# A change to a kernel

A Trainium2 kernel in raw Bass. Each change is traced through the code before it is run; then its result is given, and at the end why.

## The inputs

From the reference program:

~~~python
D_MODEL = 1024
BATCH = 1
SEQ = 512
DEPTH = 1
MEM_LEN = 256
ATT_HEADS = 16
ATT_KV_HEADS = 4
ATT_HEAD_DIM = 64
WINDOW = 128
HG_HEADS = 8
HG_DK = 128
HG_DV = D_MODEL // HG_HEADS
HG_CHUNK = 64
X_HEADS = 4
X_HEAD_DIM = D_MODEL // X_HEADS
N_GROUPS = 4
EXPERTS_PER_GROUP = 8
N_EXPERTS = N_GROUPS * EXPERTS_PER_GROUP
TOP_K = 2
EXPERT_FF = 512
EPS = 1e-6
NEG_BIG = -1e30
F_FLOOR = 1e-30
ATT_Q = ATT_HEADS * ATT_HEAD_DIM
ATT_KV = ATT_KV_HEADS * ATT_HEAD_DIM
HG_K = HG_HEADS * HG_DK
HG_V = HG_HEADS * HG_DV
IN_WIDTHS = (ATT_Q, ATT_KV, ATT_KV, HG_K, HG_K, HG_V, HG_V, D_MODEL, D_MODEL)
P_IN = ATT_Q + 2 * ATT_KV + 2 * HG_K + 2 * HG_V + 2 * D_MODEL
kernel_name = "hybrid_swa_sink_hgrn2_gated_merge_hier_moe"
_drawn_inputs = setup_inputs
def setup_inputs(seed: int = 0) -> dict:
    key = jax.random.key(seed)
    ks = jax.random.split(key, 20)
    n = jax.random.normal
    D = D_MODEL
    return {
        "x": n(ks[0], (BATCH, SEQ, D), jnp.float32),
        "mem": n(ks[1], (BATCH, MEM_LEN, D), jnp.float32),
        "mix_norm": 1.0 + 0.05 * n(ks[2], (DEPTH, D), jnp.float32),
        "w_in": n(ks[3], (DEPTH, D, P_IN), jnp.float32) * D ** -0.5,
        "b_in": 0.02 * n(ks[4], (DEPTH, P_IN), jnp.float32),
        "attn_sinks": 0.5 * n(ks[5], (DEPTH, ATT_HEADS), jnp.float32),
        "hg_lb_logits": 0.5 * n(ks[6], (DEPTH, HG_K), jnp.float32),
        "hg_out_norm": 1.0 + 0.05 * n(ks[7], (DEPTH, HG_DV), jnp.float32),
        "w_out": n(ks[8], (DEPTH, D, D), jnp.float32) * D ** -0.5,
        "cross_norm": 1.0 + 0.05 * n(ks[9], (DEPTH, D), jnp.float32),
        "mem_norm": 1.0 + 0.05 * n(ks[10], (D,), jnp.float32),
        "w_cq": n(ks[11], (DEPTH, D, D), jnp.float32) * D ** -0.5,
        "w_ckv": n(ks[12], (DEPTH, D, 2 * D), jnp.float32) * D ** -0.5,
        "w_co": n(ks[13], (DEPTH, D, D), jnp.float32) * D ** -0.5,
        "ffn_norm": 1.0 + 0.05 * n(ks[14], (DEPTH, D), jnp.float32),
        "w_router": n(ks[15], (DEPTH, D, N_GROUPS + N_EXPERTS), jnp.float32) * D ** -0.5,
        "b_router": 0.01 * n(ks[16], (DEPTH, N_GROUPS + N_EXPERTS), jnp.float32),
        "w_gate_up": n(ks[17], (DEPTH, N_EXPERTS, D, 2 * EXPERT_FF), jnp.float32) * D ** -0.5,
        "w_down": n(ks[18], (DEPTH, N_EXPERTS, EXPERT_FF, D), jnp.float32) * EXPERT_FF ** -0.5,
        "final_norm": 1.0 + 0.05 * n(ks[19], (D,), jnp.float32),
    }
def setup_inputs(seed=0):
    import zlib
    import numpy as np
    out = dict(_drawn_inputs(seed))
    spreads = {}
    factors = {'attn_sinks': 8.0,
     'cross_norm': 3.005,
     'mem_norm': 2.872,
     'ffn_norm': 2.717,
     'b_router': 6.891}
    for name, (base, spread) in spreads.items():
        noise = np.random.default_rng([zlib.crc32(name.encode()), seed]).standard_normal(out[name].shape)
        drawn = base * np.exp(spread * noise) if base else spread * noise
        out[name] = __import__('jax').numpy.asarray(drawn.astype(out[name].dtype))
    for name, factor in factors.items():
        out[name] = (out[name] * factor).astype(out[name].dtype)
    return out
~~~

## The kernel

This version passes the check below. Parts that the changes do not touch are left out, as marked.

~~~python
import numpy as np
import concourse.bass as bass
from concourse import mybir
from concourse.alu_op_type import AluOpType as ALU
from contextlib import ExitStack
F32 = mybir.dt.float32
BF16 = mybir.dt.bfloat16
I32 = mybir.dt.int32
U32 = mybir.dt.uint32
ACT = mybir.ActivationFunctionType
AX = mybir.AxisListType
P = 128
SEQ, D, MEM = 512, 1024, 256
NT, MT, KC = SEQ // P, MEM // P, D // P
HEADS, KVH, HD = 16, 4, 64
# ... lines 16 to 20 left out
ATT_SCALE, X_SCALE = HD ** -0.5, XD ** -0.5
C_QA, C_KA, C_VA, C_QH, C_FH, C_IH, C_OG, C_GA, C_GH = 0, 1024, 1280, 1536, 2560, 3584, 4608, 5632, 6656
# ... lines 23 to 35 left out
HALF_K, HALF_T = KC // 2, SEQ // 2
class Steps:
    def __init__(self, eng, sem, turn=0, per=0):
        self.eng, self.sem, self.base, self.per, self.n = eng, sem, turn * per, per, 0
# ... lines 40 to 44 left out
    def link(self, ins):
        self.did(ins)
        self.sync()
    def close(self):
        assert self.n == self.per, f"{self.n} steps in a turn, not {self.per}"
class Order:
    def __init__(self, eng):
        self.eng, self.last = eng, None
    def ended(self, sem, value):
        self.last = (sem, value)
# ... lines 55 to 58 left out
def build_kernel(nc, x, mem, x_turned, mem_turned, columns_in, w_in, b_in, attn_sinks, w_out, w_cq, w_ckv, w_co, ffn_norm,
                 w_router, b_router, w_gate_up, w_down, final_norm, out):
    with ExitStack() as whole:
        def sb(name, shape, dt=F32, ctx=whole):
            return ctx.enter_context(nc.sbuf_tensor(name, shape, dt))
        psum = [whole.enter_context(nc.psum_tensor(f"bank{i}", [P, 512], F32)) for i in range(8)]
        ident = sb("ident", [P, P])
        ones = sb("ones", [P, P])
# ... lines 67 to 72 left out
        cols = sb("cols", [P, 101])
        bias_in, g_mix, g_mem, g_cross, g_ffn, lb_in, gn_hg = (
            cols[:, a:b] for a, b in ((0, 60), (60, 68), (68, 76), (76, 84), (84, 92), (92, 100), (100, 101)))
        mem_r = sb("mem_r", [P, MT])
# ... lines 77 to 85 left out
        k_mem, v_mem = memory_views(kv_rows)
        h_rows = kv_rows
        ring_flat = sb("ring", [P, 4, D])
        ring = ring_flat[:].rearrange("p b (k f) -> p b k f", f=P)
        weights_landed = {n: [whole.enter_context(nc.semaphore(f"{n}_landed{i}")) for i in range(WB)]
                          for n in ("gate_up_lo", "gate_up_hi", "down")}
        ring_landed = [whole.enter_context(nc.semaphore(f"ring_landed{q}")) for q in range(4)]
        mem_home, k_home = (nc.dram_tensor(n, (P, KC, MEM), F32, kind="Internal").ap() for n in ("mem_home", "k_home"))
# ... lines 94 to 100 left out
        h_mix = sb("h_mix", [P, KC, SEQ], ctx=front_scope)
        mean_v = sb("mean_v", [P, P], ctx=front_scope)
        h_sums = sb("h_sums", [P, 4, HALF_K, HALF_T], ctx=front_scope)
# ... lines 104 to 106 left out
        k_dup = flat_0[2][:, 0:KVH * SEQ].rearrange("p (h t) -> p h t", t=SEQ)
        v_kv = flat_0[2][:, KVH * SEQ:KVH * SEQ + NT * KVH * HD].rearrange("p (n f) -> p n f", n=NT)
# ... lines 109 to 115 left out
        weights = [weights_0, weights_1, weights_2]
        cross_phase(nc, psum, locals())
        expert_phase(nc, psum, locals())
def memory_views(kv):
    return kv[:, 0:2].rearrange("p t d -> p (t d)").rearrange("p (k t) -> p k t", t=MEM), kv[:, 2:4]
# ... lines 121 to 125 left out
def columns(w, n, first=0):
    return w[first // P + n]
def token_quarters(h):
    return [[h[:, a * HALF_K:(a + 1) * HALF_K, b * HALF_T:(b + 1) * HALF_T] for b in range(2)] for a in range(2)]
def setup_phase(nc, psum, v):
    g = v
    with ExitStack() as ctx:
        def sb(name, shape, dt=F32):
            return ctx.enter_context(nc.sbuf_tensor(name, shape, dt))
        def sem(name):
            return ctx.enter_context(nc.semaphore(name))
        x_t = sb("x_first", [P, KC, SEQ])
        k_mem, h_mix, ring = g["k_mem"], g["h_mix"], g["ring"]
        mem_t = sb("mem_t", [P, KC, MEM])
        x_rows = g["x_rows"]
        mem_rows = sb("mem_rows", [P, MT, D])
        squares = sb("squares", [P, D])
        diag = sb("diag", [P, NT, P])
        rstd = sb("rstd", [P, SEQ])
        mem_rstd = sb("mem_rstd", [P, MEM])
        ss, ln, r, a = (sb(n, [P, MT + NT]) for n in ("ss_0", "ln_0", "r_0", "a_0"))
        v_bias = sb("v_bias", [P, KVH * HD])
        sinks = sb("sinks", [P, HEADS])
        lb_e = sb("lb_e", [P, NJ])
# ... lines 150 to 157 stand in the diff
        lb_exp, steps, h_done, h_summed = sem("lb_exp"), sem("setup_steps"), sem("h_mix_set"), sem("h_summed")
        mm_done, evac = sem("block_mm"), sem("block_read")
        ident, ones = g["ident"], g["ones"]
        mem_cols, x_cols = slice(0, MT), slice(MT, MT + NT)
        block = ctx.enter_context(nc.Block())
        wide_loads = [(sinks[:], g["attn_sinks"][0].partition_broadcast(P)),
                      (v_bias[:], g["b_in"][0, C_VA:C_QH].partition_broadcast(P)),
# ... lines 165 to 170 stand in the diff
                src = columns(g["w_ckv"], n) if n < KC else columns(g["w_in"], n - KC, C_KA)
# ... lines 172 to 189 stand in the diff
            cols = (C_FH, C_QH, C_IH, C_QA, C_OG, C_GA, C_GH)
            for q in (0, 1, 4, 6, 2, 3, 5):
                c = cols[q]
                sp.dma_start(g["slot_at"][q], columns(g["w_in"], 0, c)).then_inc(g["win_landed"][q], 16)
            sp.wait_ge(evac, KC)
            sp.dma_start(g["k_home"], k_mem).then_inc(mem_spilled, 16)
# ... lines 196 to 207 stand in the diff
                    if before + t:
                        act.wait_ge(squared, before + t)
                    c = cols.start + t
                    act.activation(squares[:], rows[:, t], ACT.Square, scale=D ** -0.5,
                                   accum_out=ss[:, c:c + 1]).then_inc(squared, 1)
                act.wait_ge(squared, before + n)
                act.activation(ln[:, cols], ss[:, cols], ACT.Ln, bias=g["eps"][:, 0:1]).then_inc(rooted, 1)
                act.wait_ge(rooted, 1 if before == 0 else 3)
                act.activation(r[:, cols], ln[:, cols], ACT.Exp, scale=-0.5).then_inc(rooted, 1)
            act.wait_ge(mem_landed, 16)
            root(mem_rows, MT, mem_cols, 0)
            act.wait_ge(steps, 1)
# ... lines 220 to 225 stand in the diff
            for t, c in ((ident, 0.0), (ones, 1.0), (g["mean_d"], 1.0 / D), (g["eps"], EPS), (g["tri"], 1.0),
                         (g["swa_mask"], 0.0), (g["level_mask"], 1.0), (g["chunk_keep"], 1.0)):
                st.did(pool.memset(t[:] if t is not g["chunk_keep"] else t, c))
            st.sync()
            st.did(pool.affine_select(out=ident[:], in_=ident[:], compare_op=ALU.not_equal, fill=1.0, base=0,
                                      pattern=[[-1, P]], channel_multiplier=1))
            st.did(pool.affine_select(out=g["tri"][:], in_=g["tri"][:], compare_op=ALU.is_gt, fill=0.0, base=0,
                                      pattern=[[1, P]], channel_multiplier=-1))
            m = g["swa_mask"]
            st.did(pool.affine_select(out=m[:], in_=m[:], compare_op=ALU.is_ge, fill=NEG, base=P,
# ... lines 236 to 256 left out
            quarter = token_quarters(h_mix)
            t_1, t_2, t_3, t_4 = (g["h_sums"][:, i] for i in range(4))
            pool.wait_ge(h_done, KC)
            pool.tensor_tensor(t_1, quarter[0][1], quarter[0][0], ALU.subtract).then_inc(h_summed, 1)
            pool.tensor_tensor(t_3, quarter[1][1], quarter[0][1], ALU.subtract).then_inc(h_summed, 1)
            pool.wait_ge(h_summed, 1)
            pool.tensor_tensor(t_2, quarter[1][1], t_1, ALU.subtract).then_inc(h_summed, 1)
            pool.wait_ge(h_summed, 3)
            pool.tensor_tensor(t_4, quarter[1][0], t_2, ALU.subtract).then_inc(h_summed, 1)
            pool.wait_ge(h_summed, 4)
        @block.tensor
# ... lines 268 to 293 stand in the diff
                memory_keys(n)
            for n in range(KC, BLOCKS):
                weights_in(n)
                for t in range(1 if n < KC + 2 else NT):
                    for k in range(KC):
                        if n == KC:
# ... lines 300 to 314 stand in the diff
                for t in range(tiles):
# ... lines 316 to 328 stand in the diff
            st.link(dve.tensor_tensor(lb[:], lb_e[:], lb_e[:], ALU.subtract))
            pk, b = g["pack"], g["bias_in"]
            for c, col in enumerate((C_FH, C_QH, C_OG, C_GA, C_GH)):
                st.did(dve.tensor_scalar(pk[:, :, c], b[:, col // P:col // P + NJ], -1.0, None, ALU.mult))
            for c, col in enumerate((C_QH, C_QA, C_OG)):
# ... lines 334 to 373 stand in the diff
    with ExitStack() as ctx:
        def sb(name, shape, dt=F32, c=ctx):
            return c.enter_context(nc.sbuf_tensor(name, shape, dt))
        mix = g["mix"]
        with ExitStack() as inner:
            def t2(name, shape=(P, SEQ)):
                return [sb(f"{name}{i}", list(shape), c=inner) for i in range(2)]
            def sem(name):
                return inner.enter_context(nc.semaphore(name))
            ring = g["slot_at"]
# ... lines 384 to 386 left out
            kcur, vcur = t2("kcur"), t2("vcur", (P, NT, HD))
# ... lines 388 to 402 left out
            mem_t = g["h_sums"][:, 1:3].rearrange("p i k t -> p (i k t)").rearrange("p (k t) -> p k t", t=MEM)
# ... lines 404 to 408 left out
            h_mix = g["h_mix"]
# ... lines 410 to 423 left out
            sinke, mst, diag, ost, om, osqd, rst, fin = (sem("sink_exp"), sem("mixer_steps"), sem("diag_mm"),
# ... lines 425 to 432 left out
            tiles = [(u, n, half) for u in range(2) for n in range(NT) for half in range(2) if n or half]
# ... lines 434 to 443 left out
            quarter = token_quarters(h_mix)
# ... lines 445 to 448 left out
            cols = (C_FH, C_QH, C_IH, C_QA, C_OG, C_GA, C_GH)
# ... lines 450 to 457 left out
            def _(sp):
# ... lines 459 to 463 left out
                for n in range(5):
                    sp.dma_start(g["y_dram"][n * part_rows:(n + 1) * part_rows, :].rearrange("(p a) d -> p (a d)", p=P),
                                 h_mix[:, 0:6].rearrange("p k t -> p (k t)")).then_inc(y_defined, 16)
                with sp.Fori(1, NJ) as j:
                    for q in FREED:
                        src = g["w_in"][bass.ds(sp.snap(cols[q] // P + j), 1)].rearrange("o p k f -> (o p) k f")
                        freed(j, q)
                        sp.dma_start(ring[q], src).then_inc(landed[q], 16)
                def values_in(n):
                    sp.dma_start(ring[n % NB], columns(g["w_ckv"], KC + n)).then_inc(landed[n % NB], 16)
# ... lines 474 to 477 left out
                sp.dma_start(mem_t, g["mem_home"]).then_inc(mem_back, 16)
# ... lines 479 to 482 left out
                for q in range(4):
                    sp.dma_start(g["ring"][:, q], columns(g["w_out"], q)).then_inc(g["ring_landed"][q], 16)
# ... lines 485 to 487 left out
                sp.dma_start(g["k_mem"], g["k_home"]).then_inc(k_back, 16)
# ... lines 489 to 491 left out
            def _(pool):
                def sums_of(t, par, pos):
                    a, b = (ring[q] for q in PAIRS_OF[pos])
                    n = 3 * t + pos
                    s_1, s_2, s_4 = w_sums[(par + pos) % 2]
                    low, high = slice(0, HALF_K), slice(HALF_K, KC)
# ... lines 498 to 509 left out
                def join(t, par, pos, i):
                    first, second = both(par, pos)
                    half, part, read = ((first[:, 0:HALF_T], parts[0], 2), (second[:, HALF_T:], parts[2], 5),
                                        (second[:, 0:HALF_T], parts[1], 6))[i]
                    pool.wait_ge(taken, ITEMS * t + PAIR_AT[pos] + read)
                    pool.tensor_tensor(half, half, part, ALU.add).then_inc(joined, 1)
# ... lines 516 to 563 left out
            def _(pe):
# ... lines 565 to 569 left out
                def product(t, par, pos, i):
                    a, b = (ring[q] for q in PAIRS_OF[pos])
                    s_1, s_2, s_4 = w_sums[(par + pos) % 2]
                    high = slice(HALF_K, KC)
# ... lines 574 to 582 left out
                    for k in range(HALF_K):
                        mm = pe.matmul(bank[:, 0:HALF_T], w[:, k], h[:, k], start=(fresh and k == 0),
                                       stop=(k == HALF_K - 1), skip_group_check=True)
                    mm.then_inc(items, 1)
                def values(t):
                    pe.wait_ge(landed[2], 16 * t + 16)
                    bank = before(t, VALUE_AT)
                    for tt in range(NT):
                        cs = slice(tt * P, (tt + 1) * P)
                        for k in range(KC):
                            mm = pe.matmul(bank[:, cs], h_mix[:, k, cs], ring[2][:, k], start=(k == 0), stop=(k == KC - 1))
# ... lines 594 to 622 left out
                def first_block():
                    pe.wait_ge(g["ring_landed"][0], 16 * 4)
                    pe.wait_ge(fin, 1 + HALF_K)
                    bank = before(NJ, NB + 1)
                    for k in range(HALF_K):
                        pe.matmul(bank[:], g["ring"][:, 0, k], mix[:, k], start=(k == 0), stop=False)
                def memory_values(n):
# ... lines 630 to 634 left out
                    for tt in range(MT):
                        for k in range(KC):
                            mm = pe.matmul(bank[:, tt * P:(tt + 1) * P], mem_t[:, k, tt * P:(tt + 1) * P],
                                           ring[q][:, k], start=(k == 0), stop=(k == KC - 1))
# ... lines 639 to 657 left out
                def transposes(first, last):
                    for i in range(first, last):
                        u, n, half = tiles[i]
                        bank = (SA, SB_)[i // 4 % 2]
                        src = sc[:, u, n, P * half:P * half + P]
                        mm = pe.transpose(bank[:, i % 4 * P:(i % 4 + 1) * P], src, ident[:])
                    mm.then_inc(ptr, 1)
                def piece(q, m, mp):
                    if q == 0:
# ... lines 667 to 671 left out
                        for u, n in units:
                            bank, c, w = score_at(u, n)
                            rows = slice(u * HD, (u + 1) * HD)
# ... lines 675 to 678 left out
                        for c in range(NT):
                            for u in range(2):
                                own = slice(c * P + u * 64, c * P + u * 64 + 64)
                                mm = pe.matmul(MX0[u * 64:(u + 1) * 64, c * 64:(c + 1) * 64], kh[mp][:, own],
                                               qh[mp][:, own], start=True, stop=True)
                        mm.then_inc(diag, 1)
# ... lines 685 to 713 left out
                    if q == 6:
# ... lines 715 to 717 left out
                        for c in range(NT):
                            cs = slice(c * P, (c + 1) * P)
# ... lines 720 to 725 left out
                        for n in range(NT):
                            for half in ((0, 1) if n else (1,)):
                                for u in range(2):
                                    mm = pe.matmul(MX1[u * HD:(u + 1) * HD, n * P:(n + 1) * P],
                                                   vcur[mp][:, n - 1 + half], pt[:, tile_no[u, n, half]],
                                                   start=(half == 0 or n == 0), stop=(half == 1), skip_group_check=True)
# ... lines 732 to 736 left out
            def _(act):
                act.preload_act_table_set(LN_EXP_SET)
                def head_now(t, par, kv):
                    act.activation(now[par][:], g["pack"][:, t, :], ACT.Copy).then_inc(cur, 1)
                    act.activation(kcur[par][:], g["k_dup"][:, kv, :], ACT.Copy).then_inc(k_cur, 1)
                def later(t):
                    return not (isinstance(t, int) and t == 0)
                def read(t, par, pos, i):
                    first, second = both(par, pos)
                    at = ITEMS * t + PAIR_AT[pos] + i
                    n = 3 * t + pos
                    low, high = slice(0, HALF_T), slice(HALF_T, SEQ)
                    dst, of = ((parts[0], None), (first[:, low], 0), (parts[1], None), (second[:, high], 1), (parts[2], None),
                               (second[:, low], 1), (first[:, high], 0))[i]
# ... lines 751 to 765 left out
                    if c is None:
                        act.activation(dst, bank, ACT.Copy).then_inc(taken, 1)
                    else:
                        if (pos, i) == (0, 3):
                            act.wait_ge(cur, t + 1)
                        act.activation(dst, bank, ACT.Identity, bias=now[par][:, c:c + 1]).then_inc(taken, 1)
                def gate(t, par, pos, of, dst, c):
                    src = both(par, pos)[of]
                    act.wait_ge(joined, 3 * (3 * t + pos) + (1 if of == 0 else 3))
                    act.wait_ge(taken, ITEMS * t + PAIR_AT[pos] + 7)
                    if c is None:
                        act.activation(dst, src, ACT.Exp, scale=-1.0).then_inc(exps, 1)
                    else:
                        act.wait_ge(cur, t + 1)
                        act.activation(dst, src, ACT.Exp, bias=now[par][:, c:c + 1], scale=-1.0).then_inc(exps, 1)
                def turn(t, par, m, kv, kvn):
# ... lines 782 to 835 left out
                    act.activation(vcur[par][:], g["v_kv"][:, :, bass.ds(kv * HD, HD)], ACT.Copy).then_inc(v_cur, 1)
# ... lines 837 to 842 left out
                def memory_rows(n):
                    act.wait_ge(items, ITEMS * NJ + ITEMS + n + 1)
                    act.wait_ge(proj_done, NJ)
                    for t in range(MT):
# ... lines 847 to 849 left out
                def decay(i, m, src):
                    act.wait_ge(dif, 8 * m + i + 1)
                    act.activation(src[:], src[:], ACT.Exp).then_inc(exd, 1)
# ... lines 853 to 862 left out
                def row_exps(m, mp, first, last):
                    for u, n in units[first:last]:
                        w = slice(P if n == 0 else 0, 2 * P)
                        act.activation(sc[:, u, n, w], sc[:, u, n, w], ACT.Exp, bias=negm[:, u, n:n + 1],
                                       accum_out=rs[:, u, n:n + 1]).then_inc(pex, 1)
                def scaled(m, mp, u):
                    if u == 0:
                        act.wait_ge(den_set, m + 1)
                    for n in range(NT):
                        w = slice(P if n == 0 else 0, 2 * P)
# ... lines 873 to 882 left out
                def levels_out(m, mp):
                    act.wait_ge(lev, 7 * m + 2)
                    act.wait_ge(ke_r, 2 * m + 1)
                    first = AL0[:, 0:256].rearrange("p (c t) -> p c t", t=64)
                    second = AL0[:, 256:384].rearrange("p (c t) -> p c t", t=32)
                    act.activation(aa[0:64, :, 64:128], first[0:64], ACT.Copy).then_inc(acc, 1)
# ... lines 889 to 899 left out
            def _(dve):
# ... lines 901 to 998 left out
                def add(l, m, mst_, n):
# ... lines 1000 to 1008 left out
                    for i in range(l, l + n):
# ... lines 1010 to 1012 left out
                        for u in range(2):
                            rows = slice(u * 64, (u + 1) * 64)
# ... lines 1015 to 1019 left out
                def piece(q, m, mp, k):
                    order.wait()
                    if q == 0:
                        dve.wait_ge(qk, m + 1)
                        dve.wait_ge(diag, m + 1)
                        for u in range(2):
                            own = slice(u * 64, (u + 1) * 64)
# ... lines 1027 to 1085 left out
def cross_phase(nc, psum, g):
# ... lines 1087 to 1089 left out
    with ExitStack() as ctx:
        def sb(name, shape, dt=F32):
            return ctx.enter_context(nc.sbuf_tensor(name, shape, dt))
        def sem(name):
            return ctx.enter_context(nc.semaphore(name))
        def over(tile, width):
            return tile[:].rearrange("p k f -> p (k f)").rearrange("p (k t) -> p k t", t=width)
        x_t = sb("x_t", [P, KC, SEQ])
        h_rows, k_mem, v_mem, ring, x_rows = g["h_rows"], g["k_mem"], g["v_mem"], g["ring"], g["x_rows"]
        W1, W2 = g["weights"][1], g["weights"][2]
        W0 = g["weights"][0]
# ... lines 1101 to 1103 left out
        w_sums = [[spare[:, 12 * i + HALF_K * n:12 * i + HALF_K * (n + 1)] for n in range(3)] for i in range(2)]
        sq = o_x
        sc = [over(W2[0], MEM)[:, NT * i:NT * (i + 1)] for i in range(2)]
        pt = [over(W2[0], SEQ)[:, 2 * MT + MT * i:2 * MT + MT * (i + 1)] for i in range(2)]
# ... lines 1108 to 1124 left out
        landed = g["ring_landed"]
        mm_done, evac = sem("c_block_mm"), sem("c_block_read")
# ... lines 1127 to 1143 left out
        both = ln[:, 0:NT * NE].rearrange("p (t e) -> p t e", e=NE)
# ... lines 1145 to 1149 left out
        def _(sp):
            def weights(pair):
                sp.wait_ge(mm_done, items_of(pair - 2))
                for n in (2 * pair, 2 * pair + 1):
                    src = columns((g["w_out"], g["w_cq"], g["w_co"])[n // KC], n % KC)
                    sp.dma_start(ring[:, n % 4], src).then_inc(landed[n % 4], 16)
            for pair in range(2, 6):
                weights(pair)
            load_chunk(sp, g, 0, 0, "gate_up_lo")
            for pair in range(6, 8):
                weights(pair)
            load_chunk(sp, g, 1, 1, "down")
            for pair in range(8, 10):
                weights(pair)
# ... lines 1164 to 1166 left out
            for pair in range(10, 12):
                weights(pair)
            load_chunk(sp, g, 2, 2, "gate_up_lo")
            sp.wait_ge(mm_done, items_of(3 * PAIRS - 1))
# ... lines 1171 to 1177 left out
        def _(pool):
            pool.iota(rev[:], [[-1, EPG]], base=EPG, channel_multiplier=0,
                      allow_small_or_imprecise_dtypes=True).then_inc(consts, 1)
            def sums_of(pair):
                a, b = ring[:, 2 * pair % 4], ring[:, (2 * pair + 1) % 4]
# ... lines 1183 to 1185 left out
                if pair >= 2:
                    pool.wait_ge(mm_done, items_of(pair - 2))
# ... lines 1188 to 1212 left out
        def _(pe):
            def block_in(n):
                pe.wait_ge(landed[n % 4], 16 * (3 + n // 4 + 1))
            def bank_of(item):
                if item >= 2:
                    pe.wait_ge(evac, item - 1)
# ... lines 1219 to 1227 left out
            def whole(block, act, order=range(KC), ready=None):
                block_in(block)
                bank_of(first_item(block // 2) + block % 2)
                whole_ks(block, act, range(KC), 0, KC - 1, order, ready).then_inc(mm_done, 1)
            def product(pair, act, i):
# ... lines 1233 to 1253 left out
                mm.then_inc(mm_done, 1)
# ... lines 1255 to 1257 left out
            def head_scores(h):
                pe.wait_ge(evac, items_of(PAIRS + h))
# ... lines 1260 to 1267 left out
            def turn_probs(h):
                pe.wait_ge(normed, h + 1)
                for m in range(MT):
                    if h:
                        pe.wait_ge(rows, MT * h - MT + m + 1)
# ... lines 1273 to 1276 left out
            def values(h):
                pe.wait_ge(rows, MT * (h + 1))
# ... lines 1279 to 1287 left out
            def route_rows(i):
                n = TURNED[i]
                pe.wait_ge(evac, items_of(2 * PAIRS + n // 2) - (1 if n >= 2 and n % 2 else 0))
                if i == 0:
# ... lines 1292 to 1294 left out
                    pe.wait_ge(rows, MT * XH)
# ... lines 1296 to 1305 left out
            whole_ks(0, mix, range(HALF_K, KC), 0, KC - 1).then_inc(mm_done, 1)
# ... lines 1307 to 1334 left out
            first, second = 2 * KC, 2 * KC + 1
# ... lines 1336 to 1349 left out
            whole_ks(first, o_x, late, 0, KC - 1).then_inc(mm_done, 1)
            whole_ks(second, o_x, late, 0, KC - 1).then_inc(mm_done, 1)
# ... lines 1352 to 1374 left out
        def _(act):
            act.preload_act_table_set(LN_EXP_SET)
            act.dma_start(x_t[:], g["x_turned"]).then_inc(x_back, 16)
            act.dma_start(w_r[:], g["w_router"][0].rearrange("(k p) f -> p k f", p=P)).then_inc(w_r_landed, 16)
            act.dma_start(gf_row[:], g["ffn_norm"][0].partition_broadcast(P)).then_inc(gf_landed, 16)
            for i, k in enumerate(TURNED):
                act.wait_ge(evac, k + 1 if k < 2 else first_item(k // 2) + (6 if k % 2 else 7))
                act.activation(hg[:, k], x_t[:, k], ACT.Copy, scale=g["g_cross"][:, k:k + 1]).then_inc(hg_set, 1)
                act.activation(sq[:, k], x_t[:, k], ACT.Square).then_inc(squared, 1)
# ... lines 1384 to 1388 left out
            for h in range(XH):
                act.wait_ge(maxed, h + 1)
                if h >= 2:
                    act.wait_ge(turned, MT * (h - 1))
# ... lines 1393 to 1396 left out
                def rows_of(h):
                    for m in range(MT):
                        act.wait_ge(turned, MT * h + m + 1)
# ... lines 1400 to 1428 left out
        def _(dve):
            def whole_out(block, k, dst, add):
                item = first_item(block // 2) + block % 2
                dve.wait_ge(mm_done, item + 1)
                if add:
                    dve.tensor_tensor(dst[:, k], dst[:, k], psum[item % 2][:], ALU.add).then_inc(evac, 1)
                else:
                    dve.tensor_copy(dst[:, k], psum[item % 2][:]).then_inc(evac, 1)
            def products_out(pair, dst, add, first=0, last=7):
                k = 2 * pair % KC
                low, high = slice(0, HALF_T), slice(HALF_T, SEQ)
                for i in range(first, last):
                    block, half, again = ((0, low, None), (0, low, 0), (1, low, None), (1, high, None), (1, high, 3),
                                          (1, low, 2), (0, high, None))[i]
                    item = first_item(pair) + i
                    dve.wait_ge(mm_done, item + 1)
                    here, bank = dst[:, k + block, half], psum[item % 2][:, 0:HALF_T]
                    if again is not None:
                        dve.wait_ge(evac, first_item(pair) + again + 1)
                    if add or again is not None:
                        dve.tensor_tensor(here, here, bank, ALU.add).then_inc(evac, 1)
                    else:
                        dve.tensor_copy(here, bank).then_inc(evac, 1)
# ... lines 1452 to 1495 left out
            dve.wait_ge(hg_set, HALF_K)
# ... lines 1497 to 1617 left out
CHUNKS = {"gate_up_lo": ("w_gate_up", 0, 0), "gate_up_hi": ("w_gate_up", 1, 1), "down": ("w_down", None, 2)}
def load_chunk(eng, g, e, w, name):
    source, half, at = CHUNKS[name]
    dst = g["weights"][w][at][:]
    if half is None:
        src = g[source][0].rearrange("e (u p c) f -> e p u (c f)", u=2, c=2)[bass.ds(e, 1)].rearrange("o p u f -> (o p) u f")
        dst = dst.rearrange("p (u c) f -> p u (c f)", u=2)
    else:
        src = g[source][0].rearrange("e (h p c) f -> e h p (c f)", h=2, c=4)[bass.ds(e, 1), half].rearrange("o p f -> (o p) f")
        dst = dst.rearrange("p c f -> p (c f)")
    eng.dma_start(dst, src).then_inc(g["weights_landed"][name][w], 16)
# ... lines 1629 to 1633 left out
def expert_phase(nc, psum, g):
# ... lines 1635 to 1639 left out
    with ExitStack() as ctx:
        def sb(name, shape, dt=F32, c=ctx):
            return c.enter_context(nc.sbuf_tensor(name, shape, dt))
        def sem(name, c=ctx):
            return c.enter_context(nc.semaphore(name))
        weights = g["weights"]
# ... lines 1646 to 1680 left out
        def gather(pe, q, bank, whole=False):
# ... lines 1682 to 1710 left out
        def down(pe, q, w, bank, swapped=False):
            for f in range(FC):
                half, c = divmod(f, 2)
# ... lines 1714 to 1722 left out
        with ExitStack() as inner:
# ... lines 1724 to 1768 left out
            def tensor_main(pe):
# ... lines 1770 to 1801 left out
                def turn(e, q, w, i, j):
                    pe.wait_ge(gath_got, e + 1)
                    after(pe, hid, e - 1)
                    first = isinstance(e, int) and e == 0
# ... lines 1806 to 2107 left out
def finish_phase(nc, psum, g, v, ctx):
    x_rows, eps, R = g["h_rows"], g["eps"], g["routing"]
    y_dram, y_stored = v["y_dram"], v["stored"]
    def sb(name, shape, dt=F32):
        return ctx.enter_context(nc.sbuf_tensor(name, shape, dt))
    def sem(name):
        return ctx.enter_context(nc.semaphore(name))
# ... lines 2115 to 2121 left out
        sem(n) for n in ("g_landed", "sq_done", "fin_done", "out_stored", "pe_summed"))
# ... lines 2123 to 2174 left out
    def vector_last(dve):
        k = Steps(dve, v["table_steps"], 1, v["TABLE"] + 1 + NT)
        dve.wait_ge(g_landed, 16)
        for t in range(NT):
# ... lines 2179 to 2181 left out
            for n, bank in enumerate(sum_banks(t)):
                half = slice(n * 512, (n + 1) * 512)
# ... lines 2184 to 2226 left out
~~~

## The check

Each version is built for the chip and then run in the instruction-level simulator with its race detector on. The run must end, and the outputs must be finite and agree with the reference within bounds. A version can fail by a data race, a semaphore race, a deadlock, NaN or inf, wrong values, a read of memory that it has not written, or a refusal by the build. The simulator fills memory that was never written with NaN and refuses most reads of bytes that still belong to an earlier tile.

## Change 1, to the kernel above

~~~diff
--- before.py
+++ after.py
@@ -150,8 +150,10 @@
         lb = sb("lb", [P, NJ])
         g_mix, g_mem, lb_in = g["g_mix"], g["g_mem"], g["lb_in"]
         x_landed, x_t_landed, mem_landed = sem("x_landed"), sem("x_turned_landed"), sem("mem_landed")
-        mem_t_landed = [sem(f"mem_turned_landed{i}") for i in range(2)]
-        cols_landed, wide_landed = sem("columns_landed"), sem("wide_rows_landed")
+        MEM_PARTS = (slice(0, 2), slice(2, 4), slice(4, KC))
+        mem_t_landed = [sem(f"mem_turned_landed{i}") for i in range(len(MEM_PARTS))]
+        first_landed = sem("first_half_landed")
+        small_landed = sem("columns_and_wide_rows_landed")
         const, mem_spilled = sem("const"), sem("mem_spilled")
         mem_got = sem("mem_got")
         squared, rooted, spread, spread_mm = sem("squared"), sem("rooted"), sem("diag_set"), sem("rstd_spread")
@@ -165,6 +167,7 @@
                       (g["router_b"][:], g["b_router"][0].partition_broadcast(P)),
                       (g["i_bias"], g["b_in"][0, C_IH:C_OG].partition_broadcast(P))]
         BLOCKS = KC + 4
+        BANKS = 6
         @block.sync
         def _(sp):
             def weights(n):
@@ -172,18 +175,22 @@
                 if n >= 4:
                     sp.wait_ge(mm_done, n - 3)
                 sp.dma_start(ring[:, n % 4], src).then_inc(g["ring_landed"][n % 4], 16)
-            def memory(half):
-                ks = slice(half * HALF_K, (half + 1) * HALF_K)
-                sp.dma_start(mem_t[:, ks], g["mem_turned"][:, ks]).then_inc(mem_t_landed[half], 16)
+            def memory(part):
+                ks = MEM_PARTS[part]
+                sp.dma_start(mem_t[:, ks], g["mem_turned"][:, ks]).then_inc(mem_t_landed[part], 16)
+            first = columns(g["w_ckv"], 0)
             memory(0)
-            weights(0)
+            sp.dma_start(ring[:, 0, 0:HALF_K], first[:, 0:HALF_K]).then_inc(first_landed, 16)
             memory(1)
+            sp.dma_start(ring[:, 0, HALF_K:KC], first[:, HALF_K:KC]).then_inc(g["ring_landed"][0], 16)
+            memory(2)
             for n in range(1, 4):
                 weights(n)
+            weights(4)
             sp.dma_start(x_rows[:], g["x"][0].rearrange("(n p) d -> p n d", p=P)).then_inc(x_landed, 16)
-            weights(4)
+            weights(5)
             sp.dma_start(x_t[:], g["x_turned"]).then_inc(x_t_landed, 16)
-            for n in range(5, BLOCKS):
+            for n in range(6, BLOCKS):
                 weights(n)
             sp.wait_ge(mem_got, KC)
             sp.dma_start(g["mem_home"], mem_t[:]).then_inc(mem_spilled, 16)
@@ -196,12 +203,10 @@
             sp.wait_ge(mem_spilled, 32)
         @block.scalar
         def _(act):
-            act.dma_start(g["cols"][:], g["columns_in"]).then_inc(cols_landed, 16)
+            act.dma_start(g["cols"][:], g["columns_in"]).then_inc(small_landed, 16)
             act.preload_act_table_set(LN_EXP_SET)
-            act.wait_ge(mem_t_landed[0], 16)
+            act.wait_ge(mem_t_landed[1], 16)
             act.dma_start(mem_rows[:], g["mem"][0].rearrange("(n p) d -> p n d", p=P)).then_inc(mem_landed, 16)
-            for dst, src in wide_loads:
-                act.dma_start(dst, src).then_inc(wide_landed, 16)
             act.wait_ge(const, 8)
             def root(rows, n, cols, before):
                 for t in range(n):
@@ -220,6 +225,8 @@
             act.activation(lb_e[:], lb_e[:], ACT.Exp).then_inc(lb_exp, 1)
             act.wait_ge(x_landed, 16)
             root(x_rows, NT, x_cols, MT)
+            for dst, src in wide_loads:
+                act.dma_start(dst, src).then_inc(small_landed, 16)
         @block.gpsimd
         def _(pool):
             st = Steps(pool, const)
@@ -268,26 +275,30 @@
         def _(pe):
             def weights_in(n):
                 pe.wait_ge(g["ring_landed"][n % 4], 16 * (n // 4 + 1))
-                if n >= 4:
-                    pe.wait_ge(evac, n - 3)
+                if n >= BANKS:
+                    pe.wait_ge(evac, n - BANKS + 1)
             def memory_keys(n):
-                weights_in(n)
+                if n:
+                    weights_in(n)
+                else:
+                    pe.wait_ge(first_landed, 16)
                 for k in range(KC):
                     if n == 0:
                         pe.wait_ge(mem_got, k + 1)
-                    mm = pe.matmul(psum[n % 4][:, 0:MEM], ring[:, n % 4, k], mem_t[:, k], start=(k == 0),
-                                   stop=(k == KC - 1))
+                        if k == HALF_K:
+                            weights_in(0)
+                    mm = pe.matmul(psum[n % BANKS][:, 0:MEM], ring[:, n % 4, k], mem_t[:, k], start=(k == 0), stop=(k == KC - 1))
                 mm.then_inc(mm_done, 1)
             def spread_rstd(tiles, value):
                 pe.wait_ge(spread, value)
                 for t in range(tiles):
-                    mm = pe.matmul(psum[6][:, t * P:(t + 1) * P], ones[:], diag[:, t], start=True, stop=True)
+                    mm = pe.matmul(psum[5 + value][:, t * P:(t + 1) * P], ones[:], diag[:, t], start=True, stop=True)
                 mm.then_inc(spread_mm, 1)
             pe.wait_ge(const, 9)
-            for n in range(3):
+            for n in range(4):
                 memory_keys(n)
             spread_rstd(MT, 1)
-            for n in range(3, 6):
+            for n in range(4, 6):
                 memory_keys(n)
             spread_rstd(NT, 2)
             for n in range(6, KC):
@@ -300,15 +311,15 @@
                             pe.wait_ge(h_done, k + 1)
                         ends = dict(start=(k == 0), stop=(k == KC - 1))
                         if n < KC + 2:
-                            mm = pe.matmul(psum[n % 4][:], ring[:, n % 4, k], h_mix[:, k], **ends)
+                            mm = pe.matmul(psum[n % BANKS][:], ring[:, n % 4, k], h_mix[:, k], **ends)
                         else:
-                            mm = pe.matmul(psum[n % 4][:, t * P:(t + 1) * P], h_mix[:, k, t * P:(t + 1) * P],
+                            mm = pe.matmul(psum[n % BANKS][:, t * P:(t + 1) * P], h_mix[:, k, t * P:(t + 1) * P],
                                            ring[:, n % 4, k], **ends)
                 mm.then_inc(mm_done, 1)
         @block.vector
         def _(dve):
             st = Steps(dve, steps)
-            dve.wait_ge(cols_landed, 16)
+            dve.wait_ge(small_landed, 16)
             def root(tiles, cols, first):
                 dve.wait_ge(rooted, 2 if first == 0 else 4)
                 newton(dve, st, r[:, cols], a[:, cols], ss[:, cols], g["eps"][:, 0:1])
@@ -316,13 +327,29 @@
                     last = dve.tensor_scalar(diag[:, t], ident[:], r[:, first + t:first + t + 1], None, ALU.mult)
                 last.then_inc(spread, 1)
             for k in range(KC):
-                if k % HALF_K == 0:
-                    dve.wait_ge(mem_t_landed[k // HALF_K], 16)
+                if k in (0, 2, 4):
+                    dve.wait_ge(mem_t_landed[k // 2], 16)
                 dve.tensor_scalar(mem_t[:, k], mem_t[:, k], g_mem[:, k:k + 1], None, ALU.mult).then_inc(mem_got, 1)
             st.link(dve.tensor_tensor(lb_e[:], lb_in[:], lb_in[:], ALU.subtract))
             dve.wait_ge(const, 9)
             root(MT, mem_cols, 0)
             dve.tensor_copy(g["mem_r"][:], r[:, mem_cols]).then_inc(mem_got, 1)
+            def keys_out(n):
+                dve.wait_ge(mm_done, n + 1)
+                dve.tensor_tensor(k_mem[:, n, :], psum[n % BANKS][:, 0:MEM], mem_rstd[:], ALU.mult).then_inc(evac, 1)
+            dve.wait_ge(spread_mm, 1)
+            st.link(dve.tensor_scalar(mem_rstd[:], psum[6][:, 0:MEM], 1.0, None, ALU.mult))
+            for n in range(4):
+                keys_out(n)
+            root(NT, x_cols, MT)
+            dve.wait_ge(spread_mm, 2)
+            st.link(dve.tensor_scalar(rstd[:], psum[7][:], 1.0, None, ALU.mult))
+            dve.wait_ge(x_t_landed, 16)
+            for k in range(KC):
+                dve.scalar_tensor_tensor(h_mix[:, k], x_t[:, k], g_mix[:, k:k + 1], rstd[:], ALU.mult,
+                                         ALU.mult).then_inc(h_done, 1)
+            for n in range(4, KC):
+                keys_out(n)
             dve.wait_ge(lb_exp, 1)
             st.link(dve.reciprocal(lb[:], lb_e[:]))
             st.link(dve.tensor_tensor(lb_e[:], lb_e[:], lb[:], ALU.mult))
@@ -334,40 +361,22 @@
                 st.did(dve.tensor_copy(pk[:, :, 5 + c], b[:, col // P:col // P + NJ]))
             st.did(dve.tensor_copy(pk[:, :, 8], lb[:]))
             st.did(dve.tensor_scalar(pk[:, :, 9], lb[:], -1.0, 1.0, ALU.mult, ALU.add))
-            dve.wait_ge(wide_landed, 16 * len(wide_loads))
+            dve.wait_ge(small_landed, 16 + 16 * len(wide_loads))
             st.did(dve.tensor_copy(pk[:, :, 10:12], sinks[:].rearrange("p (j u) -> p j u", u=2)))
-            def keys_out(n):
-                dve.wait_ge(mm_done, n + 1)
-                dve.tensor_tensor(k_mem[:, n, :], psum[n % 4][:, 0:MEM], mem_rstd[:], ALU.mult).then_inc(evac, 1)
-            dve.wait_ge(spread_mm, 1)
-            st.link(dve.tensor_scalar(mem_rstd[:], psum[6][:, 0:MEM], 1.0, None, ALU.mult))
-            for n in range(3):
-                keys_out(n)
-            root(NT, x_cols, MT)
-            for n in range(3, 6):
-                keys_out(n)
-            dve.wait_ge(spread_mm, 2)
-            st.link(dve.tensor_scalar(rstd[:], psum[6][:], 1.0, None, ALU.mult))
-            dve.wait_ge(x_t_landed, 16)
-            for k in range(KC):
-                dve.scalar_tensor_tensor(h_mix[:, k], x_t[:, k], g_mix[:, k:k + 1], rstd[:], ALU.mult,
-                                         ALU.mult).then_inc(h_done, 1)
-            for n in range(6, KC):
-                keys_out(n)
             for q in range(2):
                 n = KC + q
                 dve.wait_ge(mm_done, n + 1)
                 for u in range(2):
                     src = slice(u * HD, (u + 1) * HD)
                     for half in range(2):
-                        last = dve.tensor_scalar(g["k_dup"][half * HD:(half + 1) * HD, 2 * q + u], psum[n % 4][src, :],
+                        last = dve.tensor_scalar(g["k_dup"][half * HD:(half + 1) * HD, 2 * q + u], psum[n % BANKS][src, :],
                                                  b[src, C_KA // P + q:C_KA // P + q + 1], None, ALU.add)
                 last.then_inc(evac, 1)
             for q in range(2):
                 n = KC + 2 + q
                 dve.wait_ge(mm_done, n + 1)
                 c = q * P
-                dve.tensor_tensor(g["v_kv"][:, :, c:c + P], psum[n % 4][:].rearrange("p (t f) -> p t f", f=P),
+                dve.tensor_tensor(g["v_kv"][:, :, c:c + P], psum[n % BANKS][:].rearrange("p (t f) -> p t f", f=P),
                                   v_bias[:, c:c + P].unsqueeze(1).broadcast_to([P, NT, P]), ALU.add).then_inc(evac, 1)
 def mixer_phase(nc, psum, g):
     ident, eps = g["ident"], g["eps"]
~~~

### Trace

1. The hunks in order.
- Semaphores: `mem_t_landed` grows to three, for parts k 0:2, 2:4 and 4:8. `first_landed` is new. `cols_landed` and `wide_landed` merge into `small_landed`.
- `BANKS = 6` is new.
- SP: block 0 loads in two halves, on `first_landed` and `ring_landed[0]`. `weights(4)` moves before `x_rows`, `weights(5)` before `x_t`.
- ACT: the `cols` load increments `small_landed`. `mem_rows` waits on `mem_t_landed[1]`. The wide loads move to the end of the ACT block and increment `small_landed`.
- PE: the bank is `n % 6` and the evac wait is `n - 5`. The spreads go to banks 6 and 7. The order is keys 0-3, spread 1, keys 4-5, spread 2, keys 6-7.
- DVE: waits on `small_landed` at 16 and at `16 + 16 * len(wide_loads)`. Keys, `root(NT, x_cols, MT)` and `h_mix` move ahead of the `lb` and `pack` work. Banks become `n % 6` and `psum[7]`.

2. Can `dve.wait_ge(small_landed, 16)` be met by a wide load instead of the `cols` load? The printed `wide_loads` has four entries (sinks, `v_bias`, `router_b`, `i_bias`), so five DMAs increment by 16, to 80 in total. The Trainium skill, "DMA: Bandwidth & Descriptors", warns that two DMAs in flight on one semaphore can fill each other's count, and that completion is not FIFO per issuing engine. Issue order on ACT therefore orders nothing, and a chain through waits is needed.
- The wide loads are issued after `act.wait_ge(steps, 1)` in ACT's stream.
- `steps` is the semaphore of `st = Steps(dve, steps)`, so DVE instructions increment it.
- The first DVE line after `Steps` is `dve.wait_ge(small_landed, 16)`. Every `st` instruction follows it, the first being `st.link(dve.tensor_tensor(lb_e[:], lb_in[:], lb_in[:], ALU.subtract))`.
- So `steps >= 1` implies that the wait at 16 has passed, and at that moment only the `cols` DMA had been issued on this semaphore.
- The bodies of `did` and `sync` are left out.
The wide increments are ordered behind the first wait by `act.wait_ge(steps, 1)`.

3. The second wait, at 80, is the full count of all five DMAs, so only all of them meet it. Can it block? ACT reaches the wide loads after `root(x_rows, NT, x_cols, MT)`, which needs `x_landed` and ACT's own semaphores. DVE's wait at 80 is not upstream of those. The printed readers `sinks` (pack copy) and `v_bias` (last loop) both stand after the wait at 80, as do the final `evac` increments. The readers of `router_b` and `i_bias` lie in lines left out. No other printed line used `wide_landed`.

4. The memory parts. DVE at k=0 waits on `mem_t_landed[0]` (k 0,1), at k=2 on `[1]` (k 2,3), at k=4 on `[2]` (k 4 to 7). Each semaphore has one DMA and is waited at 16. PE reads `mem_t[:, k]` in block 0 after `mem_got >= k + 1`. The ninth `mem_got` increment (`mem_r`) is unchanged and follows the eight on VectorE's strict FIFO queue. The index `k // 2` matches the slices.

5. Block 0 in halves. PE waits `first_landed >= 16`, reads `ring[:, 0, 0..3]`, and at k=4 calls `weights_in(0)`, which waits `ring_landed[0] >= 16`, incremented by the half `HALF_K:KC`. Does `ring_landed[0]` keep its count? It receives the second half (16), block 4 (32) and block 8 (48): three increments, as before, matching `16 * (3 + n // 4 + 1)` in `cross_phase` and `16 * 4` in `first_block`. Block 4 is issued after `mm_done >= 1`, which follows PE's wait at 16, so that wait has one source. Block 4's overwrite of slot 0 likewise follows all block 0 matmuls, since the Trainium skill, "TensorE: Matmul & The Clock Gate", states that matmuls complete in program order. Both halves are `[128, 4, 128]` slices on both sides.

6. PSUM banks. Blocks 0-5 use banks 0-5 for the first time in this phase, with no wait. Block 6 uses bank 0 and waits `evac >= 1`, block 7 bank 1 and `evac >= 2`, block 8 bank 2 and `evac >= 3`, block 11 bank 5 and `evac >= 6`. DVE increments `evac` in block order: `keys_out` 0-3, 4-7, then 8, 9, 10, 11. So `evac >= n - 5` means block n-6 has been read from the same bank. Each read waits `mm_done >= n + 1`. Spread 1 writes `psum[5 + 1]` = bank 6, read as `psum[6][:, 0:MEM]` after `spread_mm >= 1`. Spread 2 writes bank 7, read as `psum[7][:]` after `spread_mm >= 2`. Neither shares a bank with a block. Each group opens with `start`, and each tile's group closes before the next opens in the bank. No bank has two engines at once. SP's `evac >= KC` still marks all eight `k_mem` writes.

7. The shared `diag`. DVE's second `root` rewrites `diag[:, 0..3]`, which spread 1 read. It comes after `dve.wait_ge(spread_mm, 1)`, which closes the write after read.

8. Is there a cycle of waits? In order:
- SP issues the memory parts and blocks 0-3 freely. PE runs blocks 0-3, `mm_done` = 4.
- `weights(4)` needs `mm_done >= 1`, then `x_rows` goes out; `weights(5)` needs 2, then `x_t` goes out. Block 0 needs nothing from `x`.
- Spread 1 needs `spread >= 1`: DVE's root needs `rooted >= 2`, from ACT after `mem_landed`, after `mem_t_landed[1]`. All free.
- PE runs blocks 4-5 without evac waits. DVE runs `keys_out` 0-3, then root x with `rooted >= 4`. ACT gets there after `steps >= 1` and `x_landed`. PE runs spread 2.
- `weights(6)` and `weights(7)` need `mm_done` 3 and 4. Blocks 6 and 7 need `evac` 1 and 2, already given.
- DVE writes `h_mix`, `h_done` = 8, then `keys_out` 4-7 with `mm_done` up to 8.
- Block 8 needs `mm_done >= 5` for its load, `evac >= 3` and `h_done`. Blocks 10 and 11 need `evac` 5 and 6, from `keys_out(4)` and `(5)`. `weights(11)` needs `mm_done >= 8`.
Every wait has a producer upstream of it.

9. The moved DVE lines and their neighbours. `lb_e` is written by the link (steps 1), then by ACT's Exp, and read after `dve.wait_ge(lb_exp, 1)`. ACT's value 1 still names the same link, as nothing using `st` was put ahead of it. `mem_rstd` and `rstd` are written through `st.link` before `keys_out` and the `h_mix` loop read them. Does the `mem_r` copy of `r[:, mem_cols]` conflict with the second root? That root writes `x_cols`, disjoint columns. The `pack` writes now sit directly before the `k_dup` loop; that loop reads `b` and PSUM, not `pk` or `lb`. `b` is assigned before the loop, and `cols` landed at the first wait. Are the `pack` writes and wide DMAs finished by the block's end? Later `evac` increments follow them on DVE, the wait at 80 covers the DMAs, and the block's exit handling is not printed. No new operand changes engine, dtype or memory, and no SBUF space is added.

10. Weighing. No fault was followed to a failure. The riskiest new access is DVE's read of `cols` behind `dve.wait_ge(small_landed, 16)` on a semaphore now shared by five DMAs. It is closed by `act.wait_ge(steps, 1)`, which holds the wide loads until DVE has passed that wait, and the later wait takes the full 80. The six-bank rotation is closed by `pe.wait_ge(evac, n - BANKS + 1)`. The remaining risk is a semaphore race report on `small_landed`. The forecast is a pass.

Verdict before the run: it passes the check (chance of passing: 85 in 100).

### Result

The version passed the check. It also gave the right result on a Trainium2 chip.

## Why change 1 passed

A near version failed with a data race:

~~~text
PsumBankConflict: PSUM bank conflict (core 0): DVE READ(bank0) and the earlier PE WRITE(bank0) both use PSUM bank 0, partitions 0-31, and nothing orders them: the earlier instruction is PE instruction #42 and engine DVE is only synchronized with PE instructions through #34.
Prior Instruction I-254 :  PE Matmult out=[dt.float32@bank0_set+256:[[512, 128], [1, 256]]] in=[dt.float32@mem_t_set+1792:[[2048, 128], [1, 256]], dt.float32@ring_set+896:[[4096, 128], [1, 128]]] start_tensor_calc=False stop_tensor_calc=True tile_size=(128, 128) tile_position=(0, 0)  update:S[block_mm]++1
[cut]
~~~

From that version to this one (the hunks that bear on the fault; 10 others are left out):

~~~diff
--- before.py
+++ after.py
@@ -168,6 +168,5 @@
                       (g["i_bias"], g["b_in"][0, C_IH:C_OG].partition_broadcast(P))]
         BLOCKS = KC + 4
-        def key_bank(n):
-            return psum[n % 4][:, n // 4 * MEM:(n // 4 + 1) * MEM]
+        BANKS = 6
         @block.sync
         def _(sp):
@@ -276,6 +276,6 @@
             def weights_in(n):
                 pe.wait_ge(g["ring_landed"][n % 4], 16 * (n // 4 + 1))
-                if n >= KC:
-                    pe.wait_ge(evac, n - 3)
+                if n >= BANKS:
+                    pe.wait_ge(evac, n - BANKS + 1)
             def memory_keys(n):
                 if n:
@@ -288,10 +288,10 @@
                         if k == HALF_K:
                             weights_in(0)
-                    mm = pe.matmul(key_bank(n), ring[:, n % 4, k], mem_t[:, k], start=(k == 0), stop=(k == KC - 1))
+                    mm = pe.matmul(psum[n % BANKS][:, 0:MEM], ring[:, n % 4, k], mem_t[:, k], start=(k == 0), stop=(k == KC - 1))
                 mm.then_inc(mm_done, 1)
             def spread_rstd(tiles, value):
                 pe.wait_ge(spread, value)
                 for t in range(tiles):
-                    mm = pe.matmul(psum[6][:, t * P:(t + 1) * P], ones[:], diag[:, t], start=True, stop=True)
+                    mm = pe.matmul(psum[5 + value][:, t * P:(t + 1) * P], ones[:], diag[:, t], start=True, stop=True)
                 mm.then_inc(spread_mm, 1)
             pe.wait_ge(const, 9)
@@ -337,5 +337,5 @@
             def keys_out(n):
                 dve.wait_ge(mm_done, n + 1)
-                dve.tensor_tensor(k_mem[:, n, :], key_bank(n), mem_rstd[:], ALU.mult).then_inc(evac, 1)
+                dve.tensor_tensor(k_mem[:, n, :], psum[n % BANKS][:, 0:MEM], mem_rstd[:], ALU.mult).then_inc(evac, 1)
             dve.wait_ge(spread_mm, 1)
             st.link(dve.tensor_scalar(mem_rstd[:], psum[6][:, 0:MEM], 1.0, None, ALU.mult))
~~~

The easiest place to break was the reuse of PSUM banks by the key blocks, now that PE runs keys 0 to 5 while DVE's `keys_out` lags behind. The deciding rule is in the Trainium skill, "PSUM — Partial Sum Buffer": two engines collide on a bank and quadrant even at disjoint columns, so the guard goes by bank, not by address.

With `psum[n % BANKS]`, blocks 0 to 5 own a bank each. Block n from 6 on waits `pe.wait_ge(evac, n - BANKS + 1)`, the read of block n - 6 from that bank. The spreads take banks 6 and 7.

The near version's `key_bank(n)` put block 0 at columns 0:256 of bank 0 and block 4 at 256:512, and waited on `evac` only `if n >= KC`. I-254 writes `bank0_set+256` with `stop_tensor_calc=True`: block 4's last matmul. The DVE read is cut from the message; the counts identify it as `keys_out(0)`, which stands behind `mm_done >= 1` and `spread_mm >= 1`, neither covering block 4. Blocks 0 to 3 give 32 matmuls and spread 1 gives two, so #34 ends spread 1 and #42 ends block 4. The original kernel held block 4 with `if n >= 4: pe.wait_ge(evac, n - 3)`.

The merged `small_landed` also holds: `act.wait_ge(steps, 1)` keeps the wide loads behind DVE's wait at 16.

The trace in hindsight. Step 6 decided it: each block's bank against `evac >= n - 5`, recounted as block 6 at 1, block 7 at 2, block 8 at 3, block 11 at 6. Step 7 overstates one point: spread 1 reads only `diag[:, 0]` and `diag[:, 1]`, as `MT` is 2, and the wait it names still closes that write after read. 

Step 10 ranked `small_landed` as riskiest, while the near run failed on the banks. The pass settles the doubt about a semaphore race report on `small_landed`.

Left-out lines carried parts of step 2 (bodies of `did` and `sync`), step 3 (readers of `router_b` and `i_bias`) and step 8 (waits inside `newton`). The run showed no fault there.

To carry over. When a change lets TensorE run further ahead of the VectorE reads, map each block to its PSUM bank and check that every reuse of a bank and quadrant, at other columns too, is ordered with the read of the block that last used it, as here by a wait on `evac`.
